# A change to a kernel

A Trainium2 kernel in raw Bass. Each change is traced through the code before it is run; then its result is given, and at the end why.

## The inputs

From the reference program:

~~~python
D_MODEL = 1024
BATCH = 1
SEQ = 256
DEPTH = 1
DN_HEADS = 8
DN_HEAD_DIM = 128
DN_WIDTH = DN_HEADS * DN_HEAD_DIM
DN_CONV = 4
DN_CHUNK = 64
MOBA_HEADS = 8
MOBA_HEAD_DIM = 128
MOBA_WIDTH = MOBA_HEADS * MOBA_HEAD_DIM
MOBA_BLOCK = 256
MOBA_TOPK = 3
MOBA_QCHUNK = 16
REL_BUCKETS = 32
REL_MAX_DIST = 2048
N_BRANCH = 2
SPLITS = (3 * DN_WIDTH, DN_WIDTH, DN_HEADS, DN_HEADS, 3 * MOBA_WIDTH, MOBA_WIDTH, N_BRANCH * D_MODEL)
D_IN_PROJ = sum(SPLITS)
NORM_EPS = 1e-6
NEG_INF = -1e30
kernel_name = 'hybrid_deltanet_moba_block'
_drawn_inputs = setup_inputs
def setup_inputs(seed: int = 0) -> dict:
    key = jax.random.key(seed)
    ks = jax.random.split(key, 12)
    f32 = jnp.float32
    x = jax.random.normal(ks[0], (BATCH, SEQ, D_MODEL), f32)
    norm_pre_w = 1.0 + 0.1 * jax.random.normal(ks[1], (D_MODEL,), f32)
    w_in = jax.random.normal(ks[2], (D_MODEL, D_IN_PROJ), f32) * D_MODEL ** -0.5
    b_gate = 0.1 * jax.random.normal(ks[3], (N_BRANCH * D_MODEL,), f32)
    conv_w = jax.random.normal(ks[4], (DN_CONV, 3 * DN_WIDTH), f32) * DN_CONV ** -0.5
    dn_a_log = jnp.log(jax.random.uniform(ks[5], (DN_HEADS,), f32, minval=1.0, maxval=16.0))
    dt = jnp.exp(jax.random.uniform(ks[6], (DN_HEADS,), f32, minval=math.log(1e-3), maxval=math.log(1e-1)))
    dn_dt_bias = dt + jnp.log(-jnp.expm1(-dt))
    dn_onorm_w = 1.0 + 0.1 * jax.random.normal(ks[7], (DN_HEAD_DIM,), f32)
    rel_bias = 0.5 * jax.random.normal(ks[8], (REL_BUCKETS, MOBA_HEADS), f32)
    w_branch = jax.random.normal(ks[9], (N_BRANCH, DN_WIDTH, D_MODEL), f32) * DN_WIDTH ** -0.5
    w_out = jax.random.normal(ks[10], (D_MODEL, D_MODEL), f32) * D_MODEL ** -0.5
    norm_post_w = 1.0 + 0.1 * jax.random.normal(ks[11], (D_MODEL,), f32)
    return {'x': x, 'norm_pre_w': norm_pre_w, 'w_in': w_in, 'b_gate': b_gate, 'conv_w': conv_w,
            'dn_a_log': dn_a_log, 'dn_dt_bias': dn_dt_bias, 'dn_onorm_w': dn_onorm_w,
            'rel_bias': rel_bias, 'w_branch': w_branch, 'w_out': w_out, 'norm_post_w': norm_post_w}
def setup_inputs(seed=0):
    import zlib
    import numpy as np
    out = dict(_drawn_inputs(seed))
    spreads = {}
    factors = {}
    for name, (base, spread) in spreads.items():
        noise = np.random.default_rng([zlib.crc32(name.encode()), seed]).standard_normal(out[name].shape)
        drawn = base * np.exp(spread * noise) if base else spread * noise
        out[name] = __import__('jax').numpy.asarray(drawn.astype(out[name].dtype))
    for name, factor in factors.items():
        out[name] = (out[name] * factor).astype(out[name].dtype)
    return out
~~~

## The kernel

This version passes the check below. Parts that the changes do not touch are left out, as marked.

~~~python
from contextlib import ExitStack
import numpy as np
import concourse.bass as bass
from concourse import mybir
F32 = mybir.dt.float32
F32R = mybir.dt.float32r
ALU = mybir.AluOpType
ACT = mybir.ActivationFunctionType
AX_X = mybir.AxisListType.X
P = 128
HALF = P // 2
D = 1024
SEQ = 256
NC = SEQ // P
KT = D // P
HEADS = 8
EPS = 1e-6
NEG_INF = -1e30
BUCKETS, MAX_DIST = 32, 2048
SCALE = float(P) ** -0.5
CONV = 4
BLK = 32
NBLK = P // BLK
SLOTS = 4
LEAD = 2
WARM = 7
FIRST = "KVKKVKKVKKVKVVVV"
K_TILES = [n for n, kind in enumerate(FIRST) if kind == "K"]
V_TILES = [n for n, kind in enumerate(FIRST) if kind == "V"]
EARLY = 12
GATES_A = len(FIRST)
HEAD0 = GATES_A + EARLY
PER_HEAD = 6
GATES_B = HEAD0 + HEADS * PER_HEAD
BRANCH0 = GATES_B + 2 * KT - EARLY
OUT0 = BRANCH0 + 2 * KT
TILES = OUT0 + KT
A0, A_STRIDE = 3 * HEAD0, 3 * PER_HEAD
U0, W0, UW_STRIDE = 99, 114, 18
TOKENS = {10: 0, 16: 1, 19: 2, 24: 3, 27: 4, 32: 5, 35: 6, 41: 7}
SIM = {28: 0, 29: 1, 30: 2, 31: 3, 36: 4, 37: 5, 42: 6, 43: 7}
E0 = 26
GATE_ROWS = [(60, 61), (72, 73), (88, 91), (3 * BRANCH0, 3 * BRANCH0 + 1)]
GATE_TANH = [62, 74, 94, 3 * BRANCH0 + 3]
M_TURN = 3 * BRANCH0 + 40
PAIRS = BLK // 2
STEPS = 18
SUB_AT = [56, 57, 57, 59, 60, 62, 63, 65, 66, 68, 71, 71, 72, 74, 75, 77, 79, 80]
COL_Q, COL_K, COL_V, COL_ZA = 0, D, 2 * D, 3 * D
COL_BD = 4 * D
COL_B = COL_BD + 2 * HEADS
HEAD_COLS = [COL_Q, COL_V, COL_B + D, COL_B, COL_ZA, COL_B + 3 * D]
COL_VB = COL_B + 2 * D
COL_GATE = COL_B + 4 * D
R_PRE, R_ON, ROWS = CONV * 24, CONV * 24 + 8, CONV * 24 + 9
C_ID, C_ONE, C_TRI, C_ALL = (P * i for i in range(4))
BIAS_W = 384
# ... lines 58 to 73 left out
def build(nc, x, norm_pre_w, w_in, b_gate, conv_w, dn_a_log, dn_dt_bias, dn_onorm_w, rel_bias, w_branch, w_out,
          norm_post_w, consts, onehot, out):
    with ExitStack() as ctx:
        def sb(name, shape, dt=F32):
            return ctx.enter_context(nc.sbuf_tensor(name, shape, dt))
        def sem(name):
            return ctx.enter_context(nc.semaphore(name))
        banks = ctx.enter_context(nc.psum_tensor("banks", [P, 8 * 512], F32))
        bank = [banks[:, 512 * i:512 * i + 512] for i in range(8)]
# ... lines 83 to 85 left out
        m_banks = [(bA, bB), (bank[0], bank[1])]
        raw = sb("raw", [P, SLOTS, D])
        w_hi = sb("w_hi", [P, SLOTS, D], F32R)
        w_lo = sb("w_lo", [P, SLOTS, D], F32R)
        xin = sb("xin", [P, NC, D])
        xn = res = xin
        cst = sb("cst", [P, C_ALL])
        relb = sb("relb", [BUCKETS + 1, HEADS])
# ... lines 94 to 102 left out
        bias = sb("bias", [P, HEADS, SEQ])
        tiny = sb("tiny", [P, 32])
        bd = sb("bd", [P, NC, 2 * HEADS])
        gt = sb("gt", [P, 12, NC, HEADS])
# ... lines 107 to 143 left out
        def two(start):
            return sub[:, start:start + 256].rearrange("p (c n) -> p c n", c=NC)
        u2, xl, oo, on = [two(0), two(256)], two(512), two(768), two(1024)
        v0, v0d, s1, r1, qs, v1 = (sub[:, 1280 + P * i:1280 + P * i + P] for i in range(6))
        def token_major(a):
            return a.rearrange("p k n -> p (k n)").rearrange("p (c n) -> p c n", c=NC)
# ... lines 150 to 164 left out
        bias_rows = nc.dram_tensor("bias_rows", [HEADS, BIAS_W], F32, kind="Internal").ap()
        g_rows = nc.dram_tensor("g_rows", [HEADS, SEQ], F32, kind="Internal").ap()
        m_blocks = nc.dram_tensor("m_blocks", [HEADS * NC, NBLK, BLK, BLK], F32, kind="Internal").ap()
        t_blocks = nc.dram_tensor("t_blocks", [HEADS * NC, NBLK, BLK, BLK], F32, kind="Internal").ap()
# ... lines 169 to 172 left out
        def tap(k, w, h):
            col = 24 * k + 8 * w + h
            return vec[:, col:col + 1]
        def one(a):
            return a.rearrange("p (a n) -> p a n", a=1)
        def chunks(a):
            return a.rearrange("p (c n) -> p c n", c=NC)
        def lo_done(n):
            return 2 if isinstance(n, int) and n == 0 else n + 3
        s_A = sem("s_A")
        s_A_p = sem("s_A_p")
# ... lines 184 to 225 left out
        s_gv = sem("s_gv")
        s_gz = sem("s_gz")
        s_hT = sem("s_hT")
        s_h_hi = sem("s_h_hi")
        s_h_lo = sem("s_h_lo")
        s_hi = sem("s_hi")
        s_vn = sem("s_vn")
        s_hot = sem("s_hot")
        s_ident = sem("s_ident")
        s_k0 = sem("s_k0")
        s_kact = sem("s_kact")
        s_ks_p = sem("s_ks_p")
        s_ksq = sem("s_ksq")
        s_kt_p = sem("s_kt_p")
        s_la = sem("s_la")
        s_lo = sem("s_lo")
        s_m_a = sem("s_m_a")
        s_m_b = sem("s_m_b")
        s_m_sum = sem("s_m_sum")
        s_m_turned = sem("s_m_turned")
        s_m_hi = sem("s_m_hi")
        s_m_lo = sem("s_m_lo")
        s_mdiag = sem("s_mdiag")
        s_lac = sem("s_lac")
        s_mx = sem("s_mx")
        s_nk = sem("s_nk")
        s_nmx = sem("s_nmx")
        s_o0_p = sem("s_o0_p")
        s_o1_p = sem("s_o1_p")
        s_o_f = sem("s_o_f")
        s_o_p = sem("s_o_p")
        s_o_r = sem("s_o_r")
        s_o_sq = sem("s_o_sq")
        s_o_t = sem("s_o_t")
        s_o_w = sem("s_o_w")
        s_on = sem("s_on")
        s_oo = sem("s_oo")
        s_ot_p = sem("s_ot_p")
        s_out = sem("s_out")
        s_pexp = sem("s_pexp")
        s_pn = sem("s_pn")
        s_post = sem("s_post")
        s_power = sem("s_power")
        s_pre_c = sem("s_pre_c")
        s_pre_r = sem("s_pre_r")
        s_pre_sq = [sem(f"s_pre_sq{c}") for c in range(NC)]
        s_pre_x = [sem(f"s_pre_x{c}") for c in range(NC)]
        s_pre_x0b = sem("s_pre_x0b")
        s_pre_x1a = sem("s_pre_x1a")
        s_pt = sem("s_pt")
        s_pt_p = sem("s_pt_p")
        s_pv_p = sem("s_pv_p")
        s_q_p = sem("s_q_p")
        s_qs = sem("s_qs")
        s_qs_p = sem("s_qs_p")
        s_qsq = sem("s_qsq")
        s_r1 = sem("s_r1")
        s_raw = [sem(f"s_raw{i}") for i in range(SLOTS)]
        s_relb = sem("s_relb")
        s_rnq = sem("s_rnq")
        s_rows = sem("s_rows")
# ... lines 287 to 328 left out
        def _(sp):
            for c in range(NC):
                sp.dma_start(xin[:, c, :], x[0, c * P:(c + 1) * P, :]).then_inc(s_x_in[c], 16)
            sp.dma_start(cst[:, 0:P], consts[:, 0:P]).then_inc(s_ident, 16)
            sp.dma_start(rows[0:R_PRE, :], conv_w.rearrange("k (t p) -> (k t) p", p=P)).then_inc(s_rows, 16)
            sp.dma_start(rows[R_PRE:R_ON, :], norm_pre_w.rearrange("(t p) -> t p", p=P)).then_inc(s_rows, 16)
            sp.dma_start(rows[R_ON:ROWS, :], dn_onorm_w.rearrange("(t p) -> t p", p=P)).then_inc(s_rows, 16)
            def load(n, t, src):
                if t % 2 == 0 and not (isinstance(n, int) and n < SLOTS):
                    sp.wait_ge(s_lo, n)
                slot = t % SLOTS
                sp.dma_start(raw[:, slot, :].rearrange("p (k n) -> p k n", k=src.shape[1]), src).then_inc(s_raw[slot], 16)
            def w_tile(col):
                return w_in[:, col:col + P].rearrange("(k p) n -> p k n", p=P)
            def first_load(n):
                kind, i = FIRST[n], FIRST[:n].count(FIRST[n])
                if kind == "K":
                    load(n, n, w_tile(COL_K + P * i))
                else:
                    col = COL_VB + 512 * (i // 4)
                    load(n, n, w_in[256 * (i % 4):256 * (i % 4) + 256, col:col + 512].rearrange("(k p) n -> p k n", p=P))
            def group_load(n, src):
                load(n, n, src.rearrange("(k p) n -> p k n", p=P))
            def gate_load(n, group, q):
                col = COL_GATE + 512 * group
                group_load(n, w_in[256 * q:256 * q + 256, col:col + 512])
            first_load(0)
            sp.dma_start(hot, onehot).then_inc(s_hot, 16)
            sp.dma_start(relb[0:BUCKETS, :], rel_bias).then_inc(s_hot, 16)
            first_load(1)
            sp.dma_start(cst[:, P:], consts[:, P:]).then_inc(s_cst, 16)
            sp.dma_start(wbd[:], w_in[:, COL_BD:COL_B].rearrange("(k p) n -> p k n", p=P)).then_inc(s_bd_w, 16)
            sp.dma_start(alog[:], dn_a_log.rearrange("(a n) -> a n", a=1).to_broadcast([P, HEADS])).then_inc(s_small, 16)
            sp.dma_start(dtb[:], dn_dt_bias.rearrange("(a n) -> a n", a=1).to_broadcast([P, HEADS])).then_inc(s_small, 16)
            for n in range(2, len(FIRST)):
                first_load(n)
                if n == 12:
                    sp.wait_ge(s_bd_p, 1)
                    for group in range(3):
                        part = b_gate[512 * group:512 * group + 512].rearrange("(a n) -> a n", a=1)
                        sp.dma_start(early_rows[group], part.to_broadcast([P, 512])).then_inc(s_rows_e, 16)
            for g in range(EARLY):
                gate_load(GATES_A + g, g // 4, g % 4)
            for h in range(HEADS):
                for t in range(PER_HEAD):
                    n = HEAD0 + PER_HEAD * h + t
                    load(n, n, w_tile(HEAD_COLS[t] + P * h))
            for g in range(EARLY, 2 * KT):
                gate_load(GATES_B + g - EARLY, g // 4, g % 4)
            for t in range(2 * KT):
                half, branch, q = t // 4 % 2, 1 - t // 8, t % 4
                group_load(BRANCH0 + t, w_branch[branch][256 * q:256 * q + 256, 512 * half:512 * half + 512])
            sp.wait_ge(s_pv_p, HEADS)
            sp.dma_start(post, norm_post_w.rearrange("(a n) -> a n", a=1).to_broadcast([P, D])).then_inc(s_post, 16)
            for k in range(KT):
                load(OUT0 + k, OUT0 + k, w_out[k * P:(k + 1) * P, :].rearrange("p (k n) -> p k n", k=1))
            for c in range(NC):
                load(TILES + c, TILES + c, x[0, c * P:(c + 1) * P, :].rearrange("p (k n) -> p k n", k=1))
            for c in range(NC):
                for e in range(2):
                    cols = slice(512 * e, 512 * e + 512)
                    sp.wait_ge(s_o_f, 2 * c + e + 1)
                    sp.dma_start(out[0, c * P:(c + 1) * P, cols], res[:, c, cols]).then_inc(s_out, 16)
            sp.wait_ge(s_out, 32 * NC)
        @block.gpsimd
        def _(pool):
            pool.memset(relb[BUCKETS:BUCKETS + 1, :], NEG_INF).then_inc(s_relb, 1)
            pool.wait_ge(s_relb, 1)
            pool.memset(tiny[:, 8:12], -0.5).then_inc(s_pre_r, 1)
            pool.wait_ge(s_pre_r, 1)
            pool.memset(power[:, 0], 0.5).then_inc(s_power, 1)
            pool.memset(power[:, 1], -1.0).then_inc(s_power, 1)
            pool.wait_ge(s_power, 2)
            pool.wait_ge(s_pre_sq[0], 1)
            pool.tensor_scalar(tiny[:, 0:1], tiny[:, 0:1], 1.0, EPS, ALU.mult, ALU.add).then_inc(s_pre_r, 1)
            pool.wait_ge(s_pre_sq[1], 2)
            pool.tensor_tensor(tiny[:, 1:2], tiny[:, 1:2], tiny[:, 4:5], ALU.add).then_inc(s_pre_r, 1)
            pool.wait_ge(s_pre_r, 3)
            pool.tensor_tensor(tiny[:, 2:4], tiny[:, 0:2], tiny[:, 8:10], ALU.pow).then_inc(s_pre_r, 1)
            pool.wait_ge(s_pre_r, 4)
            pool.wait_ge(s_hi, 1)
            for half in range(2):
                cols = slice(D // 2 * half, D // 2 * half + D // 2)
                pool.tensor_tensor(w_lo[:, 0, cols], raw[:, 0, cols], w_hi[:, 0, cols].bitcast(F32),
                                   ALU.subtract).then_inc(s_lo, 1)
                pool.wait_ge(s_lo, half + 1)
            pool.memset(T_all[:], 0.0).then_inc(s_T_zero, 1)
            pool.memset(t0, 0.0).then_inc(s_t_init, 1)
            pool.wait_ge(s_t_init, 1)
            for a in range(2):
                pool.memset(sub[HALF * a:HALF * a + HALF, D + a:D + 512:BLK + 2], 1.0).then_inc(s_t_init, 1)
                pool.wait_ge(s_t_init, a + 2)
            pool.wait_ge(s_T_zero, 1)
            def norms(q):
                heads = slice(2 * q, 2 * q + 2)
                pool.wait_ge(s_ksq, 4 * q + 4)
                pool.tensor_scalar(tk[:, 0, :, heads], ssqk[:, :, heads], 0.25, EPS, ALU.mult, ALU.add).then_inc(s_nk, 1)
                pool.wait_ge(s_nk, 2 * q + 1)
                pool.tensor_tensor(tk[:, 1, :, heads], tk[:, 0, :, heads], power[:, 1], ALU.pow).then_inc(s_nk, 1)
                pool.wait_ge(s_nk, 2 * q + 2)
                pool.tensor_tensor(tab[:, 0:2, heads], tk[:, 1, :, heads], gt[:, 11, :, heads], ALU.mult).then_inc(s_sig, 1)
                pool.wait_ge(s_sig, 2 * q + 1)
                pool.tensor_tensor(tab[:, 6, heads], tab[:, 0, heads], tab[:, 8, heads], ALU.mult).then_inc(s_sig, 1)
                pool.wait_ge(s_sig, 2 * q + 2)
            def value_norms(q):
                heads = slice(2 * q, 2 * q + 2)
                pool.tensor_tensor(tab[:, 2:4, heads], tk[:, 0, :, heads], power[:, 0], ALU.pow).then_inc(s_vn, 1)
                pool.wait_ge(s_vn, q + 1)
            def mask_decay(half):
                pool.wait_ge((s_E_in, s_E_in2)[half], 16)
                part = E_all[:, 4 * half:4 * half + 4].rearrange("p h c n -> p (h c) n")
                pool.affine_select(part, part, [[0, 4 * NC], [1, P]], ALU.is_ge, NEG_INF, base=0,
                                   channel_multiplier=-1).then_inc(s_Em, 1)
                pool.wait_ge(s_Em, half + 1)
            def store_blocks():
                pool.wait_ge(s_la, 8)
                for b in range(NBLK):
                    part = slice(BLK * b, BLK * b + BLK)
                    pool.dma_start(m_blocks[0:8, b].rearrange("a r n -> r a n"),
                                   la_all[part, 0:4, :, part].rearrange("p h c n -> p (h c) n")
                                   ).then_inc(s_M_out, 16)
            def load_blocks():
                pool.wait_ge(s_M_out, 16 * NBLK)
                for a in range(2):
                    lane = HALF * a + BLK * 0
                    pool.dma_start(m0[lane:lane + BLK, :], m_blocks[0:8].rearrange(
                        "a b r n -> (a b) (r n)")).then_inc(s_M_in, 16)
# ... lines 456 to 471 left out
            pool.wait_ge(s_ga, 4)
            pool.tensor_scalar(tiny[:, 24:32], tiny[:, 16:24], -1.0, 0.0, ALU.mult, ALU.add).then_inc(s_gs, 1)
            pool.wait_ge(s_gs, 7)
            for c in range(NC):
                pool.tensor_tensor(gt[:, 7, c], gt[:, 10, c], tiny[:, 24:32], ALU.mult).then_inc(s_gs, 1)
                pool.wait_ge(s_gs, 8 + c)
            pool.wait_ge(s_brow, 1)
# ... lines 479 to 507 left out
            for b in range(NBLK):
                part = slice(BLK * b, BLK * b + BLK)
                pool.dma_start(T_all[part, :, :, part].rearrange("p h c n -> p (h c) n"),
                               t_blocks[:, b].rearrange("a r n -> r a n")).then_inc(s_T_in, 16)
            def q_norm(g):
                pool.wait_ge(s_qsq, 2 * g + 2)
                pool.tensor_scalar(rnq[:, g % 2, :], ssq[:], 4 * EPS, EPS * P, ALU.add, ALU.mult).then_inc(s_rnq, 1)
                pool.wait_ge(s_rnq, g + 1)
            def o_norm(g):
                pool.wait_ge(s_so, 2 * g + 2)
                pool.tensor_tensor(so[:, 2:4], so[:, 0:2], rnq[:, g % 2, :], ALU.add).then_inc(s_f, 1)
                pool.wait_ge(s_f, 2 * g + 1)
                pool.tensor_tensor(so[:, 6:8], so[:, 2:4], tiny[:, 8:10], ALU.pow).then_inc(s_f, 1)
                pool.wait_ge(s_f, 2 * g + 2)
            def compact(g):
                if g >= 2:
                    pool.wait_ge(s_x_p, 2 * g - 2)
                la = la_all[:, g]
                pool.tensor_copy(lac[:, g % 2, 0, :].rearrange("p (b c x) -> p b c x", b=2, c=NC),
                                 la.rearrange("p c (b x) -> p b c x", b=2)[:, :, :, BLK:HALF]).then_inc(s_lac, 1)
                pool.tensor_copy(lac[:, g % 2, 1, :].rearrange("p (c x) -> p c x", c=NC), la[:, :, HALF:]).then_inc(s_lac, 1)
                pool.wait_ge(s_lac, 2 * g + 2)
            compact(0)
            compact(1)
            q_norm(0)
            for g in range(HEADS):
                if g == HEADS - 1:
                    pool.wait_ge(s_sc, 2 * HEADS)
                    pool.dma_start(late_rows, b_gate[1536:2048].rearrange("(a n) -> a n", a=1).to_broadcast([P, 512])
                                   ).then_inc(s_rows_l, 16)
                o_norm(g)
                if g + 1 < HEADS:
                    q_norm(g + 1)
                if g + 2 < HEADS:
                    compact(g + 2)
            pool.memset(tiny[:, 14:15], 4 * EPS).then_inc(s_pre_c, 1)
            pool.wait_ge(s_pre_c, 1)
            for c in range(NC):
                pool.wait_ge(s_o_sq, 2 * c + 1)
                pool.tensor_tensor(tiny[:, 28 + c:29 + c], tiny[:, 24 + 2 * c:25 + 2 * c], tiny[:, 14:15],
                                   ALU.add).then_inc(s_o_t, 1)
                pool.wait_ge(s_o_t, 2 * c + 1)
                pool.wait_ge(s_o_sq, 2 * c + 2)
                pool.tensor_tensor(tiny[:, 28 + c:29 + c], tiny[:, 28 + c:29 + c],
                                   tiny[:, 25 + 2 * c:26 + 2 * c], ALU.add).then_inc(s_o_t, 1)
                pool.wait_ge(s_o_t, 2 * c + 2)
                pool.tensor_tensor(tiny[:, 30 + c:31 + c], tiny[:, 28 + c:29 + c], tiny[:, 8:9],
                                   ALU.pow).then_inc(s_o_r, 1)
                pool.wait_ge(s_o_r, c + 1)
        @block.scalar
        def _(sa):
            ac = nc.scalar.activation
            def split_hi(n, t, turn):
                sa.wait_ge(s_raw[t % SLOTS], 16 * turn)
                if not (isinstance(n, int) and n < SLOTS):
                    sa.wait_ge(s_tile, n - SLOTS + 1)
                nc.scalar.copy(w_hi[:, t % SLOTS, :], raw[:, t % SLOTS, :]).then_inc(s_hi, 1)
            sa.wait_ge(s_x_in[0], 16)
            ac(flat_bias[:, 0:D], xin[:, 0, :], ACT.Square, scale=D ** -0.5, accum_out=tiny[:, 0:1]).then_inc(s_pre_sq[0], 1)
            sa.wait_ge(s_x_in[1], 16)
            ac(flat_bias[:, D:D + D // 2], xin[:, 1, 0:D // 2], ACT.Square, scale=D ** -0.5,
               accum_out=tiny[:, 1:2]).then_inc(s_pre_sq[1], 1)
            sa.wait_ge(s_pre_r, 4)
            ac(xn[:, 0, 0:D // 2], xin[:, 0, 0:D // 2], ACT.Copy, scale=tiny[:, 2:3]).then_inc(s_pre_x[0], 1)
            ac(xn[:, 1, D // 2:], xin[:, 1, D // 2:], ACT.Copy, scale=tiny[:, 3:4]).then_inc(s_pre_x[1], 1)
            sa.wait_ge(s_vec, 1)
            for k in range(KT):
                sa.wait_ge(s_hT, k + 1)
                ac(h_hi[:, k, :], x_T[k], ACT.Copy, scale=vec[:, R_PRE + k:R_PRE + k + 1]).then_inc(s_h_hi, 1)
            sa.wait_ge(s_hi, 1)
            split_hi(1, 1, 1)
            sa.wait_ge(s_bd_w, 16)
            nc.scalar.copy(wbd2[:, :, 0:2 * HEADS], wbd[:]).then_inc(s_bd_hi, 1)
            def gates(S):
                if S == 7:
                    sa.wait_ge(s_bd, 1)
                    ac(gt[:, 0], bd[:, :, 0:HEADS], ACT.Tanh, scale=0.5).then_inc(s_ga, 1)
                    sa.wait_ge(s_gv, 2)
                    ac(gt[:, 2], gt[:, 1], ACT.Abs).then_inc(s_ga, 1)
                    sa.wait_ge(s_ga, 2)
                    ac(gt[:, 3], gt[:, 2], ACT.Exp, scale=-1.0).then_inc(s_ga, 1)
                    sa.wait_ge(s_small, 32)
                    ac(tiny[:, 16:24], alog[:], ACT.Exp).then_inc(s_ga, 1)
                    sa.wait_ge(s_gs, 1)
                    ac(gt[:, 5], gt[:, 4], ACT.Ln).then_inc(s_ga, 1)
# ... lines 593 to 596 left out
            def decay(i):
                h, c = i // NC, i % NC
                sa.wait_ge(s_Em, h // 4 + 1)
                ac(E_all[:, h, c, :], E_all[:, h, c, :], ACT.Exp, bias=ng[:, c, h:h + 1]).then_inc(s_E, 1)
            def key_front(j, s):
                a = j % 2
                if s == 0:
                    sa.wait_ge(s_tile, K_TILES[j] + 1)
                    if j >= 2:
                        sa.wait_ge(s_kact, j - 1)
                    ac(acc[:, a, :], bank[a][:, 0:SEQ], ACT.Copy, scale=tap(CONV - 1, 1, j)).then_inc(s_tap0, 1)
                elif s == 2:
                    sa.wait_ge(s_tap, 3 * j + 3)
                    ac(tacc[:, a, :], acc[:, a, :], ACT.Tanh, scale=0.5).then_inc(s_tanh, 1)
            def key_tokens(j):
                sa.wait_ge(s_kt_p, j + 1)
                ps = bD[:, 0:256]
                for c in range(NC):
                    if j or c:
                        sa.wait_ge(s_ksq, 2 * j + c)
                    ac(junk[:, 0:P], ps[:, P * c:P * c + P], ACT.Square,
                       accum_out=ssqk[:, c, j:j + 1]).then_inc(s_ksq, 1)
                nc.scalar.copy(k0_all[:, j, :], ps[:, 0:P]).then_inc(s_k0, 1)
            def value_front(i):
                group, c = i // NC, i % NC
                if c == 0:
                    sa.wait_ge(s_vg_p, group + 1)
                else:
                    sa.wait_ge(s_tile, V_TILES[4 * group + 3] + 1)
                nc.scalar.copy(vtok_all[:, c, 512 * group:512 * group + 512],
                               ((bE, bF), (bB, bE))[group][c]).then_inc(s_vtok, 1)
            def store_blocks():
                sa.wait_ge(s_la, 16)
                for b in range(NBLK):
                    part = slice(BLK * b, BLK * b + BLK)
                    sa.dma_start(m_blocks[8:16, b].rearrange("a r n -> r a n"),
                                   la_all[part, 4:8, :, part].rearrange("p h c n -> p (h c) n")
                                   ).then_inc(s_M_out2, 16)
            def load_blocks():
                sa.wait_ge(s_M_out2, 16 * NBLK)
                for a in range(2):
                    lane = HALF * a + BLK * 1
                    sa.dma_start(m0[lane:lane + BLK, :], m_blocks[8:16].rearrange(
                        "a b r n -> (a b) (r n)")).then_inc(s_M_in2, 16)
            def gate_tanh(group):
                sa.wait_ge(s_gate_b, 2 * group + 2)
                ac(th[group], th[group], ACT.Tanh, scale=0.5).then_inc(s_gate_th, 1)
            def m_parts(half, b):
                sa.wait_ge(s_m_turned, half + 1)
                k = 4 * half + 2 * b
                nc.scalar.copy(m_hi[:, k:k + 2, :], m_banks[half][b].rearrange("p (k n) -> p k n", k=2)).then_inc(s_m_hi, 1)
            def front(h, s):
                n = HEAD0 + PER_HEAD * h + s // 3 - 1
                t, ps = s // 3 - 1, bank[n % 2][:, 0:SEQ]
                if s == 8:
                    sa.wait_ge(s_tap, 24 + 6 * h + 6)
                    ac(tacc[:], acc[:], ACT.Tanh, scale=0.5).then_inc(s_tanh, 1)
                if s % 3:
                    return
                sa.wait_ge(s_tile, n + 1)
                if t < 2:
                    if t == 0:
                        sa.wait_ge(s_kact, HEADS)
                        if h:
                            sa.wait_ge(s_act, h)
                    ac(acc[:, t, :], ps, ACT.Copy, scale=tap(CONV - 1, 2 * t, h)).then_inc(s_tap0, 1)
                elif t < 4:
                    if t == 2 and h:
                        sa.wait_ge(s_sc_p, h)
                    nc.scalar.copy(bT[:, t - 2, :], ps).then_inc(s_bT, 1)
                else:
                    if h:
                        sa.wait_ge(s_gz, 2 * (h - 1) + t - 3)
                    ac(tz[:, t - 4, :], ps, ACT.Tanh, scale=0.5).then_inc(s_tz, 1)
            def stage_a(g, s):
                vb = vb2[:, g % 2]
                if s == 13:
# ... lines 674 to 677 left out
                    for c in range(NC):
                        ac(vb[:, c, :], bA[:, P * c:P * c + P], ACT.Copy, scale=tab[:, 2 + c, g:g + 1]).then_inc(s_vb, 1)
                    sa.wait_ge(s_q_p, g + 1)
                    if g:
# ... lines 682 to 692 left out
                elif s == 19:
                    sa.wait_ge(s_rsum, g + 1)
                    ac(sc[:, 0:256], sc[:, 0:256], ACT.Copy, scale=mx[:, 6:7]).then_inc(s_pn, 1)
                    ac(sc[:, 256:384], sc[:, 256:384], ACT.Copy, scale=mx[:, 7:8]).then_inc(s_pn, 1)
                elif s == 22:
                    sa.wait_ge(s_pt_p, g + 1)
# ... lines 699 to 702 left out
            def stage_w(g, s):
                if s == 1:
                    sa.wait_ge(s_v0_p, g + 1)
                    ac(v0d, bE[:, 0:P], ACT.Copy, scale=tab[:, 6, g:g + 1]).then_inc(s_v0, 1)
                    ac(v0, bE[:, 0:P], ACT.Copy, scale=tab[:, 0, g:g + 1]).then_inc(s_v0, 1)
                elif s == 4:
                    sa.wait_ge(s_s1_p, g + 1)
                    nc.scalar.copy(s1, bE[:, 0:P]).then_inc(s_s1, 1)
                elif s == 5:
                    sa.wait_ge(s_oo, 2 * g + 1)
                    if g:
                        sa.wait_ge(s_so, 2 * g)
                    ac(junk[:, 256:384], oo[:, 0, :], ACT.Square, scale=P ** -0.5, accum_out=so[:, 0:1]).then_inc(s_so, 1)
                elif s == 7:
                    sa.wait_ge(s_qs_p, g + 1)
                    ac(qs, bF[:, P:2 * P], ACT.Copy, scale=tab[:, 7, g:g + 1]).then_inc(s_qs, 1)
                elif s == 10:
                    sa.wait_ge(s_v1_p, g + 1)
                    ac(v1, bE[:, 0:P], ACT.Copy, scale=tab[:, 1, g:g + 1]).then_inc(s_v1, 1)
                elif s == 14:
                    sa.wait_ge(s_oo, 2 * g + 2)
                    sa.wait_ge(s_so, 2 * g + 1)
                    ac(junk[:, 256:384], oo[:, 1, :], ACT.Square, scale=P ** -0.5,
                       accum_out=so[:, 1:2]).then_inc(s_so, 1)
                elif s == 16:
                    sa.wait_ge(s_f, 2 * g + 2)
                    for c in range(NC):
                        ac(on[:, c, :], oo[:, c, :], ACT.Copy, scale=so[:, 6 + c:7 + c]).then_inc(s_on, 1)
                elif s == 20:
                    sa.wait_ge(s_ya32, g + 1)
                    nc.scalar.copy(y_hi[:, 0, g:g + 1, :], one(y32[:, 0, :])).then_inc(s_yhi_a, 1)
            for S in range(3 * OUT0):
# ... lines 735 to 743 left out
                for group in range(2):
                    done = 3 * V_TILES[4 * group + 3] + 3
                    if S in (done, done + 1):
                        value_front(2 * group + S - done)
                for g in range(HEADS):
                    stage_w(g, S - W0 - UW_STRIDE * g)
                    stage_a(g, S - A0 - A_STRIDE * g)
                    if 3 <= S - A0 - A_STRIDE * g < 3 + A_STRIDE:
                        front(g, S - A0 - A_STRIDE * g)
                if S == 47:
                    store_blocks()
                elif S == 50:
                    load_blocks()
                for group in range(4):
                    if S == GATE_TANH[group]:
                        gate_tanh(group)
                if S in (M_TURN + 1, M_TURN + 2):
                    m_parts(0, S - M_TURN - 1)
                if part == 1:
                    split_hi(n + LEAD, n + LEAD, (n + LEAD) // SLOTS + 1)
            for k in range(KT - LEAD):
                split_hi(OUT0 + k + LEAD, k + LEAD, (OUT0 + k + LEAD) // SLOTS + 1)
                if k == 2:
                    for b in range(2):
                        m_parts(1, b)
            for b in range(2 * NC):
                sa.wait_ge(s_o_p, b + 1)
                ac(squares, bank[2 + b], ACT.Square, scale=D ** -0.5,
                   accum_out=tiny[:, 24 + b:25 + b]).then_inc(s_o_sq, 1)
                sa.wait_ge(s_o_sq, b + 1)
        @block.vector
        def _(ve):
            v = nc.vector
            def split_lo(n, t):
                ve.wait_ge(s_hi, n + 1)
                if not (isinstance(n, int) and n < SLOTS):
                    ve.wait_ge(s_tile, n - SLOTS + 1)
                cols = slice(0, D)
                v.tensor_tensor(w_lo[:, t % SLOTS, cols], raw[:, t % SLOTS, cols],
                                w_hi[:, t % SLOTS, cols].bitcast(F32), ALU.subtract).then_inc(s_lo, 1)
            v.memset(acc[:, 0, :], 0.0).then_inc(s_zero, 1)
            ve.wait_ge(s_x_in[1], 16)
            v.tensor_tensor_reduce(flat_bias[:, D + D // 2:2 * D], xin[:, 1, D // 2:],
                                   xin[:, 1, D // 2:], 1.0 / D, EPS, ALU.mult, ALU.add, tiny[:, 4:5]).then_inc(s_pre_sq[1], 1)
            ve.wait_ge(s_vec_p, 1)
            v.tensor_copy(vec[:], bank[7][:, 0:ROWS]).then_inc(s_vec, 1)
            ve.wait_ge(s_pre_r, 4)
            v.tensor_scalar(xn[:, 1, 0:D // 2], xin[:, 1, 0:D // 2], tiny[:, 3:4], None, ALU.mult).then_inc(s_pre_x1a, 1)
            v.tensor_scalar(xn[:, 0, D // 2:], xin[:, 0, D // 2:], tiny[:, 2:3], None, ALU.mult).then_inc(s_pre_x0b, 1)
            ve.wait_ge(s_raw[0], 16)
            v.tensor_copy(w_hi[:, 0, :], raw[:, 0, :]).then_inc(s_hi, 1)
            ve.wait_ge(s_vec, 1)
            def first_lo(n, half, signal):
                cols = slice(D // 2 * half, D // 2 * half + D // 2)
                ve.wait_ge(s_hi, n + 1)
                v.tensor_tensor(w_lo[:, n, cols], raw[:, n, cols], w_hi[:, n, cols].bitcast(F32),
                                ALU.subtract).then_inc(signal, 1)
            for k in range(KT):
                ve.wait_ge(s_h_hi, k + 1)
                v.scalar_tensor_tensor(out=h_lo[:, k, :], in0=x_T[k], scalar=vec[:, R_PRE + k:R_PRE + k + 1],
                                       in1=h_hi[:, k, :].bitcast(F32), op0=ALU.mult, op1=ALU.subtract).then_inc(s_h_lo, 1)
# ... lines 805 to 811 left out
            def gates(S):
# ... lines 813 to 827 left out
                elif S == 9:
                    ve.wait_ge(s_ga, 5)
                    ve.wait_ge(s_gs, 7)
                    for c in range(NC):
                        v.tensor_tensor(gt[:, 5, c], gt[:, 5, c], tiny[:, 24:32], ALU.mult).then_inc(s_gv, 1)
                    ve.wait_ge(s_gs, 9)
                    ve.wait_ge(s_gv, 4)
# ... lines 835 to 842 left out
            def conv(ps, a, w, h, base, taps):
                for i in taps:
                    if i > 1:
                        ve.wait_ge(s_tap, base + i - 1)
                    v.scalar_tensor_tensor(out=acc[:, a, i:], in0=ps[:, 0:SEQ - i], scalar=tap(CONV - 1 - i, w, h),
                                           in1=acc[:, a, i:], op0=ALU.mult, op1=ALU.add).then_inc(s_tap, 1)
            def key_front(j, s):
                a = j % 2
                if s == 0:
                    ve.wait_ge(s_tap0, j + 1)
                    conv(bank[a], a, 1, j, 3 * j, (1, 2))
                elif s == 1:
                    conv(bank[a], a, 1, j, 3 * j, (3,))
                elif s == 3:
                    ve.wait_ge(s_tanh, j + 1)
                    v.scalar_tensor_tensor(out=kT_all[:, j, :], in0=tacc[:, a, :], scalar=1.0, in1=acc[:, a, :],
                                           op0=ALU.add, op1=ALU.mult).then_inc(s_kact, 1)
            def similarity(j):
                if j % 2 == 0:
                    ve.wait_ge(s_sig, j + 1)
                ve.wait_ge(s_E, 2 * j + 2)
                ve.wait_ge(s_G_p, j + 1)
                for c in range(NC):
                    ps = (bA, bC)[j % 2][:, P * c:P * c + P]
                    v.scalar_tensor_tensor(out=la_all[:, j, c, :], in0=ps, scalar=tab[:, c, j:j + 1],
                                           in1=E_all[:, j, c, :], op0=ALU.mult, op1=ALU.mult).then_inc(s_la, 1)
            def blocks(start, size):
                return sub[:, start:start + 2 * 528].rearrange("p (b x) -> p b x", b=2)[:, :, 0:size]
            def substitution(i):
# ... lines 872 to 889 left out
                if i in (8, 9):
                    low, count, m, cols, k, width = 0, 16, 4 * i - 24, 4, 16, 8 * i - 56
                else:
                    b, q = (1, i) if i < 8 else (0, i - 10)
                    low, count = (16 * b + 13 - 2 * q, 2) if q < 7 else (16 * b, 1)
                    m, k = low // 2, low
                    cols, width = PAIRS - m, 16 * b + 16 - low
                term = products[:, 0:count * cols * width].rearrange("p (r m k) -> p r m k", r=count, m=cols)
                rows_m = m0.rearrange("p (r a k) -> p r a k", r=BLK, a=1)[:, low:low + count, :, k:k + width]
                solved = t0.rearrange("p (a m) k -> p a m k", a=1)[:, :, m:m + cols, k:k + width]
                shape = [P, count, cols, width]
                v.tensor_tensor(term, solved.to_broadcast(shape), rows_m.to_broadcast(shape), ALU.mult).then_inc(s_sub, 1)
                ve.wait_ge(s_sub, 2 * i + 1)
                v.tensor_reduce(t0.rearrange("p m k -> p k m")[:, low:low + count, m:m + cols], term, AX_X,
                                ALU.add).then_inc(s_sub, 1)
            def front(h, s):
                n = HEAD0 + PER_HEAD * h + s // 3 - 1
                t, ps = s // 3 - 1, bank[n % 2]
                if t < 2 and s % 3 < 2:
                    base = 24 + 6 * h + 3 * t
                    if s % 3 == 0:
                        ve.wait_ge(s_tap0, HEADS + 2 * h + t + 1)
                    conv(ps, t, 2 * t, h, base, ((1, 2), (3,))[s % 3])
                elif s == 9:
# ... lines 914 to 919 left out
                    v.scalar_tensor_tensor(out=act[:, h % 2], in0=tacc[:], scalar=1.0, in1=acc[:], op0=ALU.add,
                                           op1=ALU.mult).then_inc(s_act, 1)
                elif t >= 4 and s % 3 == 0:
                    ve.wait_ge(s_tz, 2 * h + t - 3)
                    v.scalar_tensor_tensor(out=(gza[:, h % 2, :] if t == 4 else gzb[:]), in0=tz[:, t - 4, :], scalar=1.0,
# ... lines 925 to 963 left out
            def stage_u(g, s):
                U, T = u2[g % 2], T_all[:, g]
# ... lines 966 to 1025 left out
            def gate_front(group, c):
                if group < 3:
                    ve.wait_ge(s_rows_e, 48)
                else:
                    ve.wait_ge(s_rows_l, 16)
                if c == 0:
                    ve.wait_ge(s_gate_p, group + 1)
                else:
                    ve.wait_ge(s_tile, GATES_A + 4 * group + 4 if group < 3 else BRANCH0)
                v.tensor_tensor(th[group][:, c, :], gate_banks[group][c], early_rows[group] if group < 3 else late_rows,
                                ALU.add).then_inc(s_gate_b, 1)
            def branch_done(group, c):
                if c == 0:
                    ve.wait_ge(s_branch_p, group + 1)
                else:
                    ve.wait_ge(s_tile, BRANCH0 + 4 * group + 4)
            def second_branch(half):
                ve.wait_ge(s_gate_th, (3, 4)[half])
                for c in range(NC):
                    branch_done(half, c)
                    part = th[2 + half][:, c, :]
                    v.scalar_tensor_tensor(out=part, in0=part, scalar=1.0, in1=branch_banks[half][c], op0=ALU.add,
                                           op1=ALU.mult).then_inc(s_m_b, 1)
            def first_branch(half):
                if half:
                    ve.wait_ge(s_m_turned, 1)
                for c in range(NC):
                    branch_done(2 + half, c)
                    part = th[half][:, c, :]
                    v.scalar_tensor_tensor(out=part, in0=part, scalar=1.0, in1=branch_banks[2 + half][c], op0=ALU.add,
                                           op1=ALU.mult).then_inc(s_m_a, 1)
                    ve.wait_ge(s_m_a, 2 * half + c + 1)
                    ve.wait_ge(s_m_b, 2 * half + c + 1)
                    v.tensor_tensor(m_tok[c], th[2 + half][:, c, :], part, ALU.add).then_inc(s_m_sum, 1)
            def m_rest(half):
                for b in range(2):
                    ve.wait_ge(s_m_hi, 2 * half + b + 1)
                    k = 4 * half + 2 * b
                    v.tensor_tensor(m_lo[:, k:k + 2, :], m_banks[half][b].rearrange("p (k n) -> p k n", k=2),
                                    m_hi[:, k:k + 2, :].bitcast(F32), ALU.subtract).then_inc(s_m_lo, 1)
# ... lines 1066 to 1072 left out
                for g in range(HEADS):
                    stage_w(g, S - W0 - UW_STRIDE * g)
                    stage_u(g, S - U0 - UW_STRIDE * g)
                    stage_a(g, S - A0 - A_STRIDE * g)
                    if 3 <= S - A0 - A_STRIDE * g < 3 + A_STRIDE:
                        front(g, S - A0 - A_STRIDE * g)
                for i in range(STEPS):
                    if SUB_AT[i] == S:
                        substitution(i)
                for group in range(4):
                    if S in GATE_ROWS[group]:
                        gate_front(group, GATE_ROWS[group].index(S))
                for half in range(2):
                    if S == 3 * (BRANCH0 + 4 * half + 4):
                        second_branch(half)
                if S == 3 * (BRANCH0 + 12):
                    first_branch(0)
                if S == M_TURN + 2:
                    m_rest(0)
                if part == 2:
                    split_lo(n + LEAD, n + LEAD)
            first_branch(1)
            for k in range(KT - LEAD):
                split_lo(OUT0 + k + LEAD, k + LEAD)
                if k == 2:
                    m_rest(1)
            ve.wait_ge(s_post, 16)
            for c in range(NC):
                for e in range(2):
                    cols = slice(512 * e, 512 * e + 512)
                    ve.wait_ge(s_o_sq, 2 * c + e + 1)
                    v.tensor_tensor(res[:, c, cols], bank[2 + 2 * c + e], post[:, cols], ALU.mult).then_inc(s_o_w, 1)
                ve.wait_ge(s_o_w, 2 * c + 2)
                ve.wait_ge(s_o_r, c + 1)
                ve.wait_ge(s_raw[c], 16 * (TILES // SLOTS + 1))
                for e in range(2):
                    cols = slice(512 * e, 512 * e + 512)
                    v.scalar_tensor_tensor(out=res[:, c, cols], in0=res[:, c, cols], scalar=tiny[:, 30 + c:31 + c],
                                           in1=raw[:, c, cols], op0=ALU.mult, op1=ALU.add).then_inc(s_o_f, 1)
        @block.tensor
        def _(pe):
            mm = nc.tensor.matmul
            tp = nc.tensor.transpose
            pe.wait_ge(s_zero, 1)
            for n in range(WARM):
                if n == WARM - 1:
                    pe.wait_ge(s_rows, 48)
                    pe.wait_ge(s_ident, 16)
                    tp(bank[7][:, 0:ROWS], rows[0:ROWS, :], ident[0:ROWS, 0:ROWS]).then_inc(s_vec_p, 1)
                mm(bank[6][:, 0:SEQ], acc[:, 0, 0:P], acc[:, 0, :], start=True, stop=True)
            def turn(c, k):
                block = tp(x_T[k][:, P * c:P * c + P], xn[:, c, P * k:P * k + P], ident)
                if c == 1:
                    block.then_inc(s_hT, 1)
            pe.wait_ge(s_pre_x[0], 1)
            for k in range(4):
                turn(0, k)
            pe.wait_ge(s_pre_x1a, 1)
            for k in range(4):
                turn(1, k)
            pe.wait_ge(s_pre_x0b, 1)
            pe.wait_ge(s_pre_x[1], 1)
            for k in range(4, 6):
                if k == 5:
                    pe.wait_ge(s_vec, 1)
                for c in range(NC):
                    turn(c, k)
            def gates(S):
                if S == 4:
                    pe.wait_ge(s_bd_s, 1)
                    pe.wait_ge(s_h_lo, KT)
                    for k in range(KT):
                        for h_part in (h_hi, h_lo):
                            last = mm(bA[0:4 * HEADS, 0:SEQ], wbd2[:, k, :], h_part[:, k, :],
                                      start=k == 0 and h_part is h_hi, stop=k == KT - 1 and h_part is h_lo)
                    last.then_inc(s_bd_m, 1)
                elif S == 6:
# ... lines 1150 to 1186 left out
            def third(n, t, part, right_hi, right_lo, out_bank=None):
                ps = bank[t % 2 if out_bank is None else out_bank][:, 0:SEQ]
                slot = t % SLOTS
                if part == 0:
                    pe.wait_ge(s_hi, n + 1)
                elif part == 2:
                    pe.wait_ge(s_lo, lo_done(n))
                for k in range(KT):
                    w = (w_lo if part == 2 else w_hi)[:, slot, P * k:P * k + P]
                    r = (right_lo if part == 1 else right_hi)[:, k, :]
                    last = mm(ps, w, r, start=part == 0 and k == 0, stop=part == 2 and k == KT - 1)
                if part == 2:
                    last.then_inc(s_tile, 1)
            def value_third(n, part):
                i, slot = V_TILES.index(n), n % SLOTS
                group, q = i // 4, i % 4
                if part == 0:
# ... lines 1204 to 1206 left out
                for kk in range(2):
                    for c in range(NC):
                        if group == 1 and q == 0 and part == 0 and kk == 0 and c == 1:
                            pe.wait_ge(s_vtok, 1)
                        left = (h_lo if part == 1 else h_hi)[:, 2 * q + kk, P * c:P * c + P]
                        right = (w_lo if part == 2 else w_hi)[:, slot, 512 * kk:512 * kk + 512]
                        last = mm(((bE, bF), (bB, bE))[group][c], left, right, start=q == 0 and kk == 0 and part == 0,
                                  stop=q == 3 and kk == 1 and part == 2)
                        if q == 3 and kk == 1 and part == 2 and c == 0:
                            last.then_inc(s_vg_p, 1)
                if part == 2:
# ... lines 1218 to 1234 left out
            def group_third(n, part, left_hi, left_lo, banks, done):
                q, slot = n % 4, n % SLOTS
                if part == 0:
                    pe.wait_ge(s_hi, n + 1)
                elif part == 2:
                    pe.wait_ge(s_lo, lo_done(n))
                for kk in range(2):
                    for c in range(NC):
                        left = (left_lo if part == 1 else left_hi)[:, 2 * q + kk, P * c:P * c + P]
                        right = (w_lo if part == 2 else w_hi)[:, slot, 512 * kk:512 * kk + 512]
                        last = mm(banks[c], left, right, start=q == 0 and kk == 0 and part == 0,
                                  stop=q == 3 and kk == 1 and part == 2)
                        if q == 3 and kk == 1 and part == 2 and c == 0:
                            last.then_inc(done, 1)
                if part == 2:
                    last.then_inc(s_tile, 1)
            def gate_third(n, part):
                group = (n - GATES_A) // 4 if n < HEAD0 else 3
                if part == 0 and n % 4 == 0:
                    if group == 0:
                        pe.wait_ge(s_tap, 3 * HEADS)
# ... lines 1256 to 1264 left out
            def branch_third(n, part):
                group = (n - BRANCH0) // 4
                branch = 1 - group // 2
                if part == 0 and n % 4 == 0:
                    if group == 0:
                        pe.wait_ge(s_gz, 2 * HEADS)
# ... lines 1271 to 1282 left out
            def turn_m(half):
                pe.wait_ge(s_m_sum, 2 * half + 2)
                if half == 0:
                    pe.wait_ge(s_gate_b, 8)
                for k in range(4):
                    for c in range(NC):
                        last = tp(m_banks[half][k // 2][:, SEQ * (k % 2) + P * c:SEQ * (k % 2) + P * c + P],
                                  m_tok[c][:, P * k:P * k + P], ident)
                last.then_inc(s_m_turned, 1)
            def key_tokens(j):
                pe.wait_ge(s_kact, j + 1)
                if j:
                    pe.wait_ge(s_k0, j)
                else:
                    pe.wait_ge(s_h_lo, KT)
                for c in range(NC):
                    last = tp(bD[:, P * c:P * c + P], kT_all[:, j, P * c:P * c + P], ident)
                last.then_inc(s_kt_p, 1)
            def similarity(j):
                if j >= 2:
                    pe.wait_ge(s_la, 2 * (j - 1))
                else:
                    pe.wait_ge(s_gc, 3)
                for c in range(NC):
                    k = kT_all[:, j, P * c:P * c + P]
                    last = mm((bA, bC)[j % 2][:, P * c:P * c + P], k, k, start=True, stop=True)
                last.then_inc(s_G_p, 1)
# ... lines 1310 to 1349 left out
            def stage_u(g, s):
                U, T = u2[g % 2], T_all[:, g]
# ... lines 1352 to 1404 left out
            for S in range(3 * OUT0):
# ... lines 1406 to 1417 left out
                if n == 0:
                    if part == 0:
                        first_tile()
                elif n < GATES_A and FIRST[n] == "V":
                    value_third(n, part)
                elif GATES_A <= n < HEAD0 or GATES_B <= n < BRANCH0:
# ... lines 1424 to 1430 left out
            def out_products(k, c, e):
                for m, w in ((m_hi, w_hi), (m_hi, w_lo), (m_lo, w_hi)):
                    last = mm(bank[2 + 2 * c + e], m[:, k, P * c:P * c + P],
                              w[:, (OUT0 + k) % SLOTS, 512 * e:512 * e + 512],
                              start=k == 0 and m is m_hi and w is w_hi, stop=k == KT - 1 and m is m_lo)
                return last
            for k in range(KT - SLOTS):
                pe.wait_ge(s_hi, OUT0 + k + 1)
                pe.wait_ge(s_lo, lo_done(OUT0 + k))
# ... lines 1440 to 1447 left out
            for c in range(NC):
                for halves in ((range(2),) if c == 0 else ((0,), (1,))):
                    for k in range(KT - SLOTS, KT):
                        if c == 0:
                            pe.wait_ge(s_hi, OUT0 + k + 1)
                            pe.wait_ge(s_lo, lo_done(OUT0 + k))
                            pe.wait_ge(s_m_lo, k // 2 + 1)
                        for e in halves:
                            last = out_products(k, c, e)
                            if k == KT - 1:
                                last.then_inc(s_o_p, 1)
_INS = ['x', 'norm_pre_w', 'w_in', 'b_gate', 'conv_w', 'dn_a_log', 'dn_dt_bias', 'dn_onorm_w', 'rel_bias',
        'w_branch', 'w_out', 'norm_post_w']
def kernel(**inputs):
# ... lines 1462 to 1466 left out
    for name, a in [(n, np.ascontiguousarray(inputs[n])) for n in _INS] + [("consts", consts), ("onehot", onehot)]:
        arrays[f"in_{name}_dram"] = a
        args.append(nc.dram_tensor(f"in_{name}_dram", a.shape, mybir.dt.from_np(a.dtype), kind="ExternalInput").ap())
    args.append(nc.dram_tensor("out_0_dram", (1, SEQ, D), F32, kind="ExternalOutput").ap())
# ... lines 1471 to 1474 left out
~~~

## The check

Each version is built for the chip and then run in the instruction-level simulator with its race detector on. The run must end, and the outputs must be finite and agree with the reference within bounds. A version can fail by a data race, a semaphore race, a deadlock, NaN or inf, wrong values, a read of memory that it has not written, or a refusal by the build. The simulator fills memory that was never written with NaN and refuses most reads of bytes that still belong to an earlier tile. The race detector takes semaphore waits and drains, with what follows from them, as order. Queue order serves between TensorE's matmuls and transposes, except in the row-tile case below; on another engine it does not order a compute instruction's write after an earlier compute instruction's read, whatever the distance. It also counts as data races, when nothing orders them, two engines on one PSUM bank and 32-partition quadrant, reads included; two matmuls from different row tiles of one tiling mode into one bank and quadrant; and two Pool instructions in which different Q7 cores both read or both write the same 16 partitions, the cores being counted from each operand's start partition. A wait on an engine's compute instruction covers its earlier compute instructions. Most reads of SBUF or PSUM bytes last written under another tensor's name are refused, padding included.

## Change 1, to the kernel above

~~~diff
--- before.py
+++ after.py
@@ -253,6 +253,9 @@
         s_o0_p = sem("s_o0_p")
         s_o1_p = sem("s_o1_p")
         s_o_f = sem("s_o_f")
+        s_o_d = sem("s_o_d")
+        s_o_m = sem("s_o_m")
+        s_o_e = sem("s_o_e")
         s_o_p = sem("s_o_p")
         s_o_r = sem("s_o_r")
         s_o_sq = sem("s_o_sq")
@@ -388,6 +391,8 @@
                 for e in range(2):
                     cols = slice(512 * e, 512 * e + 512)
                     sp.wait_ge(s_o_f, 2 * c + e + 1)
+                    if c == 1 and e == 1:
+                        sp.wait_ge(s_o_e, 1)
                     sp.dma_start(out[0, c * P:(c + 1) * P, cols], res[:, c, cols]).then_inc(s_out, 16)
             sp.wait_ge(s_out, 32 * NC)
         @block.gpsimd
@@ -546,14 +551,13 @@
                 pool.wait_ge(s_o_sq, 2 * c + 1)
                 pool.tensor_tensor(tiny[:, 28 + c:29 + c], tiny[:, 24 + 2 * c:25 + 2 * c], tiny[:, 14:15],
                                    ALU.add).then_inc(s_o_t, 1)
-                pool.wait_ge(s_o_t, 2 * c + 1)
-                pool.wait_ge(s_o_sq, 2 * c + 2)
-                pool.tensor_tensor(tiny[:, 28 + c:29 + c], tiny[:, 28 + c:29 + c],
-                                   tiny[:, 25 + 2 * c:26 + 2 * c], ALU.add).then_inc(s_o_t, 1)
-                pool.wait_ge(s_o_t, 2 * c + 2)
-                pool.tensor_tensor(tiny[:, 30 + c:31 + c], tiny[:, 28 + c:29 + c], tiny[:, 8:9],
+                pool.wait_ge(s_o_d, c + 1)
+                pool.tensor_tensor(tiny[:, 30 + c:31 + c], tiny[:, 16 + c:17 + c], tiny[:, 8:9],
                                    ALU.pow).then_inc(s_o_r, 1)
                 pool.wait_ge(s_o_r, c + 1)
+            pool.wait_ge(s_o_m, 1)
+            pool.wait_ge(s_raw[1], 16 * (TILES // SLOTS + 1))
+            pool.tensor_tensor(res[:, 1, D - 256:], res[:, 1, D - 256:], raw[:, 1, D - 256:], ALU.add).then_inc(s_o_e, 1)
         @block.scalar
         def _(sa):
             ac = nc.scalar.activation
@@ -771,6 +775,9 @@
                 ac(squares, bank[2 + b], ACT.Square, scale=D ** -0.5,
                    accum_out=tiny[:, 24 + b:25 + b]).then_inc(s_o_sq, 1)
                 sa.wait_ge(s_o_sq, b + 1)
+            sa.wait_ge(s_o_w, 4)
+            sa.wait_ge(s_o_r, 2)
+            ac(res[:, 1, D - 256:], res[:, 1, D - 256:], ACT.Copy, scale=tiny[:, 31:32]).then_inc(s_o_m, 1)
         @block.vector
         def _(ve):
             v = nc.vector
@@ -1101,12 +1108,16 @@
                 for e in range(2):
                     cols = slice(512 * e, 512 * e + 512)
                     ve.wait_ge(s_o_sq, 2 * c + e + 1)
+                    if e:
+                        ve.wait_ge(s_o_t, c + 1)
+                        v.tensor_tensor(tiny[:, 16 + c:17 + c], tiny[:, 28 + c:29 + c],
+                                        tiny[:, 25 + 2 * c:26 + 2 * c], ALU.add).then_inc(s_o_d, 1)
                     v.tensor_tensor(res[:, c, cols], bank[2 + 2 * c + e], post[:, cols], ALU.mult).then_inc(s_o_w, 1)
                 ve.wait_ge(s_o_w, 2 * c + 2)
                 ve.wait_ge(s_o_r, c + 1)
                 ve.wait_ge(s_raw[c], 16 * (TILES // SLOTS + 1))
                 for e in range(2):
-                    cols = slice(512 * e, 512 * e + 512)
+                    cols = slice(512 * e, D - 256 if c and e else 512 * e + 512)
                     v.scalar_tensor_tensor(out=res[:, c, cols], in0=res[:, c, cols], scalar=tiny[:, 30 + c:31 + c],
                                            in1=raw[:, c, cols], op0=ALU.mult, op1=ALU.add).then_inc(s_o_f, 1)
         @block.tensor
~~~

### Trace

1. The hunks, in order.
- Hunk 1 adds the semaphores `s_o_d`, `s_o_m`, `s_o_e`.
- Hunk 2 adds an SP wait `s_o_e >= 1` before the store of `res[:, 1, 512:1024]`.
- Hunk 3 (Pool) removes the second add with its waits on `s_o_t` and `s_o_sq >= 2c+2`. The pow now waits `s_o_d >= c+1` and reads `tiny[:, 16+c]`. A new add works on `res[:, 1, 768:]` and `raw[:, 1, 768:]` and increments `s_o_e`.
- Hunk 4 (ScalarE) adds an in-place Copy of `res[:, 1, 768:]` scaled by `tiny[:, 31]`, incrementing `s_o_m`.
- Hunk 5 (VectorE) adds `tiny[:, 16+c] = tiny[:, 28+c] + tiny[:, 25+2c]`, incrementing `s_o_d`.
- Hunk 6 shortens the last `scalar_tensor_tensor` (c=1, e=1) to columns 512:768.

2. Counts. `s_o_t` now gets one increment per c, from Pool: 1, then 2. VectorE waits `s_o_t >= c+1`, which matches. Can different increments meet the wait for 1? The c=1 increment comes after Pool's `wait_ge(s_o_d, 1)`, which needs the VectorE add behind that wait, so only the c=0 add can meet it. `s_o_d` goes 1, 2; its second increment needs `s_o_t >= 2`, which Pool issues after its own wait for 1. `s_o_m` and `s_o_e` each get one increment and one wait. `s_o_f` still reaches 4.

3. Deadlock? For c=0: Pool waits `s_o_sq >= 1`, adds, `s_o_t`=1. VectorE passes `s_post`, `s_o_sq >= 1`, multiplies (`s_o_w`=1), waits `s_o_sq >= 2` and `s_o_t >= 1`, adds (`s_o_d`=1), multiplies (`s_o_w`=2). Pool pows, `s_o_r`=1. VectorE finishes with `s_o_f`=2. For c=1 the waits are `s_o_sq` 3 and 4, giving `s_o_t`=2, `s_o_d`=2, `s_o_w`=4, `s_o_r`=2. ScalarE's four squares depend only on `s_o_p` and come before its new waits. It then gives `s_o_m`=1, Pool gives `s_o_e`=1, SP stores. SP issues the `x` reload that feeds `s_raw[1]` before its `s_o_f` waits, so the chain has no cycle.

4. The value waited on `s_raw[1]`. HEAD0 = 16+12 = 28, GATES_B = 28+48 = 76, BRANCH0 = 76+16-12 = 80, OUT0 = 96, TILES = 104. Slot 1 receives tiles 1, 5, ..., 101 (26 loads) and then load 105, so 27 × 16 = 432. The wait is 16 × (104//4 + 1) = 432, the final count, reached only when `x[0, 128:256]` has landed. The reload's own wait is taken at t=104 (`s_lo >= 104`) and is unchanged.

5. Inputs of the new VectorE add. `tiny[:, 28+c]` is written by Pool's add, covered by `ve.wait_ge(s_o_t, c + 1)`. `tiny[:, 25+2c]` is the `accum_out` of square b = 2c+1 (column 24+b), covered by `ve.wait_ge(s_o_sq, 2 * c + e + 1)` with e=1, values 2 and 4. All operands are SBUF, fp32, starting at partition 0, so the two inputs share a quadrant. The removed Pool wait `s_o_sq >= 2c+2` guarded this same read, which has moved behind VectorE's equal wait.

6. Is the write to `tiny[:, 16:18]` ordered after the earlier users? ScalarE wrote `tiny[:, 16:24]` by `ac(tiny[:, 16:24], alog[:], ACT.Exp)`; VectorE's wait on `s_o_sq`, a later ScalarE instruction, covers it. Pool read it in `pool.tensor_scalar(tiny[:, 24:32], tiny[:, 16:24], ...)`; VectorE's wait on `s_o_t`, a later Pool instruction, covers that, and `ve.wait_ge(s_gs, 7)` did so earlier. Parts of `gates` are left out, so other readers cannot be listed; any on Pool or ScalarE fall under the same two waits, and any on VectorE precede VectorE's own waited instructions such as `ve.wait_ge(s_m_a, ...)`. The write-after-read is closed.

7. The pow. It reads `tiny[:, 16+c]` after `pool.wait_ge(s_o_d, c + 1)` and `tiny[:, 8:9]`, the -0.5 set at the start. The sum is first square + 4·EPS + second square, as before. It writes column 30+c, last touched by the early Pool write of 24:32 and its readers; the VectorE reader in `gates` precedes the `s_o_d` increment, and the Pool readers are waited on `s_gs`.

8. Neighbours on Pool. The removed self-waits ordered add → add → pow. Now the add (write 28+c) is followed by the pow only through `s_o_t` → VectorE → `s_o_d`, so it has completed. The c=1 add follows `wait_ge(s_o_r, 1)`, and the final add follows `wait_ge(s_o_r, 2)`. It reads `tiny[:, 14:15]` and column 26 as before. All operands start at partition 0, so each core keeps its own 16 partitions.

9. Neighbours on VectorE. The new add sits between two PSUM multiplies. It writes column 16+c, which neither multiply touches, and VectorE never reads that column afterwards. It adds no PSUM access; bank 3+2c is still read only after `s_o_sq >= 2c+2`, when ScalarE's square of that bank has finished.

10. The ScalarE Copy. `res[:, 1, 768:1024]` was written by the fourth multiply, covered by `sa.wait_ge(s_o_w, 4)`, the last count. The scale `tiny[:, 31:32]` is 30+c for c=1, covered by `sa.wait_ge(s_o_r, 2)`. A Copy with a pointer scale on SBUF is a legal ScalarE form, and in-place use reads and writes the same pattern. Does it overlap the concurrent VectorE work? `slice(512 * e, D - 256 if c and e else 512 * e + 512)` gives 0:512 and 512:1024 for c=0, then 0:512 and 512:768 for c=1. The columns are disjoint from 768:1024. The stores for c=0 and for c=1, e=0 read other bytes. Both engines only read column 31, which is SBUF.

11. The final Pool add. It reads and writes `res[:, 1, 768:]` after `s_o_m >= 1`, and reads `raw[:, 1, 768:]` after 432. Both are SBUF, which matters since Pool has no PSUM access. The bytes were last written under the names `xin` (`res = xin`) and `raw`, the names now read. Nothing writes slot 1 afterwards. The Trainium skill, "SBUF — State Buffer", states that a VectorE instruction with two SBUF inputs and a GpSimd read block each other on the shared port; that costs time only.

12. The store of `res[:, 1, 512:1024]` waits `s_o_f >= 4` for 512:768 and `s_o_e >= 1` for 768:1024. The values there are (bank × post) × r + x, the same formula in two fp32 steps. Three more semaphores and no new memory; the printed line ranges put the semaphore total near 150, below the 256 on the core, of which some are reserved.

13. Weighing. No step reaches a failure. The riskiest new access is the reuse of `tiny[:, 16:18]`, closed by `ve.wait_ge(s_o_t, c + 1)` and `ve.wait_ge(s_o_sq, ...)`; next is the three-engine chain on `res[:, 1, 768:]`, closed by `s_o_w >= 4`, `s_o_m` and `s_o_e`. The remaining doubt lies in the unprinted lines and the semaphore budget. The version is expected to pass.

Verdict before the run: it passes the check (chance of passing: 88 in 100).

### Result

The version passed the check. It also gave the right result on a Trainium2 chip.

## Why change 1 passed

A near version failed with a data race:

~~~text
PsumBankConflict: PSUM bank conflict (core 0): Activation READ(banks) and the earlier DVE READ(banks) both use PSUM bank 2, partitions 0-31, and nothing orders them: the earlier instruction is DVE instruction #543 and engine Activation is only synchronized with DVE instructions through #542.
Prior Instruction I-2686 : DVE TensorTensor wait:S[s_o_p]>=1 out=[dt.float32@xin_set:[[2048, 128], [1, 512]]] in=[dt.float32@banks_set+1024:[[4096, 128], [1, 512]], dt.float32@vtok_all_set:[[2048, 128], [1, 512]]] op=AluOpType.mult  update:S[s_o_w]++1
[cut]
~~~

From that version to this one:

~~~diff
--- before.py
+++ after.py
@@ -1108,10 +1108,10 @@
                 for e in range(2):
                     cols = slice(512 * e, 512 * e + 512)
-                    ve.wait_ge(s_o_p, 2 * c + e + 1)
+                    ve.wait_ge(s_o_sq, 2 * c + e + 1)
+                    if e:
+                        ve.wait_ge(s_o_t, c + 1)
+                        v.tensor_tensor(tiny[:, 16 + c:17 + c], tiny[:, 28 + c:29 + c],
+                                        tiny[:, 25 + 2 * c:26 + 2 * c], ALU.add).then_inc(s_o_d, 1)
                     v.tensor_tensor(res[:, c, cols], bank[2 + 2 * c + e], post[:, cols], ALU.mult).then_inc(s_o_w, 1)
-                ve.wait_ge(s_o_sq, 2 * c + 2)
-                ve.wait_ge(s_o_t, c + 1)
-                v.tensor_tensor(tiny[:, 16 + c:17 + c], tiny[:, 28 + c:29 + c], tiny[:, 25 + 2 * c:26 + 2 * c],
-                                ALU.add).then_inc(s_o_d, 1)
                 ve.wait_ge(s_o_w, 2 * c + 2)
                 ve.wait_ge(s_o_r, c + 1)
~~~

The weakest place is the VectorE tail loop, where the new add was put beside the reads of `bank[2 + 2 * c + e]`. ScalarE reads the same banks in `ac(squares, bank[2 + b], ACT.Square, ...)`. The rule is in the check, and the Trainium skill, "PSUM — Partial Sum Buffer", agrees: two engines on one bank and quadrant collide, reads against reads included. The line that keeps it right is `ve.wait_ge(s_o_sq, 2 * c + e + 1)`, kept from the passing kernel. With b = 2c+e it takes the values 1 to 4, so each multiply starts after the square of its own bank has completed. At e=1 the values 2 and 4 also cover `tiny[:, 25 + 2 * c]` for the new add.

The near version waited on `s_o_p` there and took `s_o_sq >= 2c+2` only after both multiplies. VectorE and ScalarE then each waited for the matmul alone. The message shows this: DVE instruction I-2686 carries `wait:S[s_o_p]>=1` and reads `banks_set+1024`, which is 2 × 512, bank 2. The Activation read is likely the square with b=0; its line is cut. Moving the add to `tiny[:, 16:18]` is safe through `s_o_t` and `s_o_d`. The near version on a chip: not run.

The trace in hindsight. Step 1 miscounts, since its hunks 5 and 6 are one hunk of the printed diff, which has five. Step 9 decided it, naming `s_o_sq >= 2c+2` as the guard of bank 3+2c; it did not spell out the e=0 banks 2 and 4, and bank 2 is where the near version failed. The recount confirms TILES = 104 and 27 × 16 = 432. Step 6 rested partly on the left-out lines of `gates`, and step 12's semaphore total near 150 was an estimate from line ranges. The passing build and run settle both doubts: the semaphores fit and the reuse of `tiny[:, 16:18]` raised no race.

To carry over. When tail work is redistributed among engines and both ScalarE and VectorE read the same PSUM bank and quadrant, check bank by bank that waits or drains, with what follows from them, order the second reader after the first (here a wait on the first reader's semaphore), not only after the matmul both read.
